# A change to a kernel

A Trainium2 kernel in raw Bass. Each change is traced through the code before it is run; then its result is given, and at the end why.

## The inputs

From the reference program:

~~~python
D_MODEL = 1024
BATCH = 1
SEQ = 256
DEPTH = 2
N_EVEN = (DEPTH + 1) // 2
N_ODD = DEPTH // 2
D_A = D_MODEL // 2
D_B = D_MODEL // 2
CONV_A = 31
CONV_B = 3
D_IN_EVEN = 2 * D_A + 3 * D_B
D_RNN = D_MODEL
RNN_BLOCK = 256
RNN_HEADS = D_RNN // RNN_BLOCK
CONV_C = 4
LRU_C = 8.0
N_EXPERTS = 16
N_EXPERT_GROUPS = 4
EXPERTS_PER_GROUP = N_EXPERTS // N_EXPERT_GROUPS
TOP_K = 2
D_EXPERT = D_MODEL
MOE_BLOCK = 128
LN_EPS = 1e-5
ALPHA = (2.0 * DEPTH) ** 0.25
BETA = (8.0 * DEPTH) ** -0.25
HEAD_DIM = 64
A_HEADS = 4
IDX_HEADS = 8
IDX_DIM = 64
DSA_TOPK_MAX = 256
DSA_IDX_SCALE = (IDX_HEADS ** -0.5) * (IDX_DIM ** -0.5)
B_HEADS = 4
MOBA_BLOCK = 256
MOBA_TOPK = 3
MOBA_Q_CHUNK = 64
C_HEADS = 8
Q_BLOCK = 128
D_FF = 2816
ROPE_THETA = 10000.0
RMS_EPS = 1e-6
A_WIDTH = A_HEADS * HEAD_DIM
B_WIDTH = B_HEADS * HEAD_DIM
C_WIDTH = C_HEADS * HEAD_DIM
MIX_WIDTH = A_WIDTH + B_WIDTH + C_WIDTH
IN_WIDTH = sum(IN_SIZES)
_drawn_inputs = setup_inputs
def setup_inputs(seed=0):
    out = dict(first_inputs(seed))
    for name, value in second_inputs(seed + 1).items():
        if name != "x":
            out[name + "_2"] = value
    return out
def setup_inputs(seed=0):
    import zlib
    import numpy as np
    out = dict(_drawn_inputs(seed))
    spreads = {}
    factors = {'even_a_ln_g': 2.682,
     'even_a_ln_b': 2.754,
     'odd_b_gate_a': 7.209,
     'odd_b_gate_x': 6.414,
     'a_q_norm_2': 6.952,
     'a_k_norm_2': 7.623,
     'b_q_norm_2': 7.714,
     'b_k_norm_2': 7.604,
     'c_q_norm_2': 6.119,
     'c_k_norm_2': 6.311}
    for name, (base, spread) in spreads.items():
        noise = np.random.default_rng([zlib.crc32(name.encode()), seed]).standard_normal(out[name].shape)
        drawn = base * np.exp(spread * noise) if base else spread * noise
        out[name] = __import__('jax').numpy.asarray(drawn.astype(out[name].dtype))
    for name, factor in factors.items():
        out[name] = (out[name] * factor).astype(out[name].dtype)
    return out
~~~

## The kernel

This version passes the check below. Parts that the changes do not touch are left out, as marked.

~~~python
from contextlib import ExitStack
import concourse.bass as bass
from concourse import mybir
ALU = mybir.AluOpType
ACT = mybir.ActivationFunctionType
AX = mybir.AxisListType.X
F32 = mybir.dt.float32
F32R = mybir.dt.float32r
I32 = mybir.dt.int32
P = 128
SEQ = 256
TB = SEQ // P
D = 1024
KC = D // P
SLOT = 2048
RAW_SLOTS = 6
SPLIT_SLOTS = 3
AHEAD = 3
DEPTH = 2
# ... lines 20 to 23 left out
CONV_A = 31
CONV_B = 3
EVEN_IN = 2560
# ... lines 27 to 30 left out
EVEN_GROUPS = (0, 1, 3, 4, 2)
# ... lines 32 to 34 left out
NE = 16
NG = 4
EPG = NE // NG
CAP = 64
ROUNDS = SEQ // CAP
MOE_ROWS = 4
MOE_Q = KC // MOE_ROWS
MOE_CHUNKS = 3 * MOE_Q
# ... lines 43 to 48 stand in the diff
MOE_RAW_AT = MOE_OWN_AT + MOE_OWN
MOE_XT_AT = MOE_RAW_AT + RAW_SLOTS // 2
MOE_SLOTS = MOE_XT_AT + 1
D_FF = 2816
# ... lines 53 to 56 left out
HD = 64
IN_WIDTH = 3792
IN_COLS = 474
# ... lines 60 to 64 left out
NORM_FIRST = (0, 5, 13)
# ... lines 66 to 77 left out
OUT_CHUNKS = KC // 2
C_EVEN_IN = 0
C_EVEN_OUT = C_EVEN_IN + 2 * (EVEN_IN // 512)
# ... lines 81 to 102 left out
class N:
    def __init__(self, base, *terms):
        self.base = base + sum(r * k for r, k in terms if isinstance(r, int))
        self.terms = tuple((r, k) for r, k in terms if not isinstance(r, int))
    def __add__(self, n):
        return N(self.base + n, *self.terms)
    def __sub__(self, n):
        return self + (-n)
    def times(self, m):
        return N(self.base * m, *[(r, k * m) for r, k in self.terms])
    def plus(self, reg, k):
        if isinstance(reg, int):
            return self + reg * k
        return N(self.base, *self.terms, (reg, k))
    @property
    def v(self):
        out = self.base
        for r, k in self.terms:
            out = r * k + out
        return out
# ... lines 123 to 128 left out
def build_program(nc, A, out):
    ctx = ExitStack()
    with ctx:
        base = (nc.sbuf_base + 63) // 64 * 64
# ... lines 133 to 141 left out
        def sem(name):
            return ctx.enter_context(nc.semaphore(name))
        raw_base = place[0]
        raw = [at(f"raw{i}", [P, SLOT]) for i in range(RAW_SLOTS)]
        split_base = place[0]
        w_hi = [at(f"w_hi{i}", [P, SLOT], F32R) for i in range(SPLIT_SLOTS)]
        w_lo = [at(f"w_lo{i}", [P, SLOT], F32R) for i in range(SPLIT_SLOTS)]
# ... lines 149 to 154 left out
        tri_strict = at("tri_strict", [P, P])
        slot_ids = at("slot_ids", [P, P])
        earlier = at("earlier", [P, 4, 4])
# ... lines 158 to 162 left out
        ropeC = at("ropeC", [P, TB, HD])
        ropeS = at("ropeS", [P, TB, HD])
# ... lines 165 to 188 left out
        count_i = at("count_i", [P, 1], I32)
# ... lines 190 to 211 left out
        lru_t = at("lru_t", [P, 4, SEQ])
# ... lines 213 to 218 left out
        xc = at("xc", [P, KC, SEQ])
        whole_xT = nc.alloc_sbuf_tensor_at("whole_xT", [P, KC, SEQ], F32, offset=place[0])
        lru_i = at("lru_i", [P, KC, SEQ])
# ... lines 222 to 230 left out
        hid = at("hid", [P, 512])
        xe = [xe_first, at("xe1", [P, KC, 2 * CAP])]
        heT = at("heT", [P, KC, CAP])
# ... lines 234 to 243 left out
        top2 = at("top2", [P, TB, NE])
# ... lines 245 to 248 left out
        pos = at("pos", [P, TB, NE])
        gate = at("gate", [P, TB, NE])
        count_max = at("count_max", [P, 1])
# ... lines 252 to 254 left out
        own = [at(f"moe_own{i}", [P, MOE_ROWS * D]) for i in range(MOE_OWN)]
# ... lines 256 to 258 left out
        moe_ring = over("moe_split", SPLIT_SLOTS, split_base) + own + over("moe_raw", RAW_SLOTS // 2, raw_base) + over("moe_xt", 1, xt_base)
# ... lines 260 to 276 left out
        QK = at("QK", [P, TB, 2560])
# ... lines 278 to 308 left out
        acc = ctx.enter_context(nc.psum_tensor("acc", [P, 4, 512], F32))
        W = ctx.enter_context(nc.psum_tensor("W", [P, 4, 512], F32))
        landed = [sem(f"landed{i}") for i in range(RAW_SLOTS)]
        hi_ready = sem("hi_ready")
# ... lines 313 to 318 stand in the diff
        vec_ps = sem("vec_ps")
        vecs_ok = sem("vecs_ok")
        wr_ok = sem("wr_ok")
        xt_ps, xt_hi_s, xt_lo_s = sem("xt_ps"), sem("xt_hi_s"), sem("xt_lo_s")
        tm_act = sem("tm_act")
        vec_in = sem("vec_in")
        ln_in = sem("ln_in")
        ln_mv, ln_std, ln_rs = sem("ln_mv"), sem("ln_std"), sem("ln_rs")
        ln_acc0, ln_raw, ln_turned, ln_copied = sem("ln_acc0"), sem("ln_raw"), sem("ln_turned"), sem("ln_copied")
        ln_x0 = sem("ln_x0")
        x_ready = sem("x_ready")
        ev = {n: sem("ev_" + n) for n in ("pad", "a", "bx", "tp", "tr", "product", "summed", "conv", "back", "mv", "std", "an", "an_ps", "silu", "done")}
        od = {n: sem("od_" + n) for n in ("pad", "tp", "tr", "xc", "gates_in", "gates", "ri", "nla", "exp", "m2", "sqrt", "done", "sp", "sp2")}
# ... lines 332 to 339 stand in the diff
        rm = {n: sem("rm_" + n) for n in ("std", "rs", "xd", "acc0", "x0", "x1a", "row", "row_in")}
        ff = {n: sem("ff_" + n) for n in ("first", "gate", "sg", "h", "hT")}
        mx = {n: sem("mx_" + n) for n in ("in", "sq", "ss", "std", "copied", "blank", "qkp", "qkd", "dup", "qkt", "qkta", "is", "relu",
                                          "bias", "wide", "decay", "decay_sb", "z", "ln", "s", "sb", "p", "t", "te", "o", "at", "cg", "ib")}
        ov = [{n: sem(f"ov{i}_" + n) for n in ("landed", "free", "tensor", "scalar", "vector")} for i in range(DEPTH)]
        stored = sem("stored")
# ... lines 346 to 348 left out
        def split_slot(c):
            return c.base % SPLIT_SLOTS
        def landed_count(c):
            return N(16 * (c.base // RAW_SLOTS + 1), *[(r, 16 * (k // RAW_SLOTS)) for r, k in c.terms])
        def moe_count(layer, m):
            slot = m % MOE_SLOTS
# ... lines 355 to 360 stand in the diff
        def ring_freed(layer, slot):
            return MOE_LAYER * layer + MOE_LAYER - 1 - (MOE_LAYER - 1 - slot) % MOE_SLOTS + 1
        OV_STEPS = {"tensor": ("gathered", "turned", "hidden_turned", "added"),
# ... lines 364 to 396 left out
        def vec(name, i):
            return vecs[:, VEC_AT[name] + i:VEC_AT[name] + i + 1]
# ... lines 399 to 403 left out
        def rotate(eng, src_at, dst_at, heads, scratch, between=None):
            w = heads * HD
            src = proj[:, :, src_at:src_at + w].rearrange("p b (h d) -> p b h d", d=HD)
            dst = QK[:, :, dst_at:dst_at + w].rearrange("p b (h d) -> p b h d", d=HD)
# ... lines 408 to 419 left out
        def _(sp):
            def load(c, src, shape, after_moe=None):
                if after_moe is not None:
                    sp.wait_ge(moe_used, raw_freed(after_moe, slot_of(c)))
                if c.terms or c.base >= RAW_SLOTS:
                    sp.wait_ge(lo_ready, (c - (RAW_SLOTS - 1)).v)
                k, n = shape
                dst = part(raw[slot_of(c)], k * n)
                if len(dst.shape) == 2:
                    dst = dst.rearrange("p (k n) -> p k n", k=k)
# ... lines 430 to 436 stand in the diff
                        if RAW_SLOTS <= i < RAW_SLOTS + whole:
# ... lines 438 to 443 stand in the diff
            def out_pairs(c0, w, order):
                for i in range(OUT_CHUNKS):
                    load(c0 + i, rows(w, order[2 * i] * P, 2, 0, D), (2, D))
            def weight_rows(layer, m):
                e, i, q = m // MOE_CHUNKS, m % MOE_CHUNKS // MOE_Q, m % MOE_Q
                return A[("moe_w1", "moe_w3", "moe_w2")[i]][layer, e, MOE_ROWS * P * q:MOE_ROWS * P * (q + 1), :].rearrange("(p k) n -> p k n", k=MOE_ROWS)
# ... lines 450 to 453 left out
                sp.dma_start(ahead_half[:], src[:, 2, 0:512]).then_inc(ahead_in, 16)
            def fetch_shared_rows(layer, mixer_done):
                src = weight_rows(layer, MOE_AHEAD)
# ... lines 457 to 462 stand in the diff
                src = weight_rows(layer, m)
# ... lines 464 to 469 stand in the diff
                    for k in range(MOE_ROWS):
                        sp.dma_start(dst[:, k], src[:, k]).then_inc((moe_last[m - MOE_LAYER] + [moe_landed[slot]])[k], 16)
                else:
                    sp.dma_start(dst, src).then_inc(moe_landed[slot], 16)
            def moe(layer, c_end, mixer_done, last_own_free, region_free):
                def last_split(m):
                    return max(c_end - (c_end - 1 - i) % RAW_SLOTS for i in (2 * (m - MOE_RAW_AT), 2 * (m - MOE_RAW_AT) + 1))
                first, second, third = sorted(range(MOE_RAW_AT, MOE_XT_AT), key=last_split)
                sp.wait_ge(lo_ready, last_split(first))
                fetch(layer, first)
                fetch_free_rows(layer)
                if layer == 0:
                    sp.wait_ge(lo_ready, last_split(second))
                    fetch(layer, second)
                sp.wait_ge(*last_own_free)
# ... lines 485 to 497 stand in the diff
                for m in range(MOE_OWN_AT):
                    fetch(layer, m)
                sp.wait_ge(rt["logits"], layer + 1)
                for m in range(MOE_XT_AT, MOE_SLOTS):
                    fetch(layer, m)
                for m in range(MOE_SLOTS, MOE_LAYER):
                    sp.wait_ge(moe_used, MOE_LAYER * layer + m - MOE_SLOTS + 1)
                    fetch(layer, m)
# ... lines 506 to 516 left out
            def ffn(c0, l, which):
# ... lines 518 to 548 left out
                with sp.Fori(1, (FF_GROUPS - 1) // 2) as i:
                    for t in range(2):
                        c = (c0 + (2 + 3 * t)).plus(i, 6)
                        up(wg, c, i * 2 + (t + 1))
# ... lines 553 to 562 stand in the diff
            for i, name in enumerate(("odd_w_gate_a", "odd_w_gate_x")):
                sp.dma_start(gate_w[i][:].rearrange("p (k n) -> p k n", k=8), A[name].rearrange("a h (c p) j -> p (a h c) j", p=P)).then_inc(od["gates_in"], 16)
            sp.wait_ge(moe_used, ring_freed(0, MOE_RAW_AT - 2))
            fetch(1, MOE_RAW_AT - 2)
            projection(N(C_ODD_IN), A["odd_w_in"][0], 2 * D // 512, 512, 3, order=ODD_GROUPS, whole=2)
# ... lines 568 to 584 left out
        def _(pool):
# ... lines 586 to 603 left out
            pool.dma_start(wr[:], A["w_router"].rearrange("(k p) e -> p k e", p=P)).then_inc(small_in, 16)
            pool.dma_start(br[:], A["b_router"].partition_broadcast(P)).then_inc(small_in, 16)
            for l in range(DEPTH):
                for i, name in enumerate(("ln1_g", "ln1_b")):
                    pool.dma_start(expert_gain[:, l, i, :].rearrange("p (h k) -> p h k", k=MOE_ROWS),
                                   A[name][l].rearrange("(h p k) -> p h k", p=P, k=MOE_ROWS)).then_inc(small_in, 16)
# ... lines 610 to 616 stand in the diff
            g.affine_select(tri_strict[:], tri_strict[:], [[1, P]], ALU.is_gt, 0.0, base=0, channel_multiplier=-1)
            g.affine_select(earlier[:], earlier[:], [[1, 4], [-1, 4]], ALU.is_gt, 0.0, base=0, channel_multiplier=0)
            g.drain().then_inc(consts, 1)
            def layer_norm(layer):
                pool.wait_ge(me["ga"], NE * (layer + 1))
                load_ln(2 * layer)
                pool.wait_ge(x_ready, 2 * layer + 2)
                load_ln(2 * layer + 1)
            def rest(c):
                pool.wait_ge(hi_ready, c + 1)
                pool.wait_ge(lo_ready, c)
                g.tensor_tensor(w_lo[c % SPLIT_SLOTS][:], raw[c % RAW_SLOTS][:], w_hi[c % SPLIT_SLOTS][:].bitcast(F32),
                                ALU.subtract).then_inc(lo_ready, 1)
# ... lines 630 to 632 left out
            g.tensor_tensor(u_even[:, :, 1536:2048], u_even[:, :, 1536:2048], u_even[:, :, 2048:2560],
                            ALU.mult).then_inc(ev["bx"], 1)
            for c in POOL_RESTS[2:]:
                rest(c)
# ... lines 637 to 651 stand in the diff
                    src = A[name][bass.ds(l, 1)].rearrange("a d -> (a d)").partition_broadcast(P)
                    pool.dma_start(head_gain[:, i, :], src).then_inc(mx["in"], 16)
                for i, name in enumerate(("c_q_norm_2", "c_k_norm_2")):
                    for r in range(2):
                        pool.dma_start(c_gain[r * HD:(r + 1) * HD, i:i + 1], A[name][bass.ds(l, 1)].rearrange("a d -> d a")).then_inc(mx["in"], 16)
# ... lines 657 to 672 left out
        def _(act):
            s = nc.scalar
            def split(c, cols=SLOT, after_moe=None):
                if after_moe is not None:
                    act.wait_ge(moe_used, MOE_LAYER * (after_moe + 1))
                act.wait_ge(landed[slot_of(c)], landed_count(c).v)
                if c.terms or c.base >= SPLIT_SLOTS:
                    act.wait_ge(used, (c - (SPLIT_SLOTS - 1)).v)
                s.activation(part(w_hi[split_slot(c)], cols), part(raw[slot_of(c)], cols), ACT.Copy).then_inc(hi_ready, 1)
            def turned(call, gain, b):
# ... lines 683 to 708 left out
            def block_root(layer, b):
                act.wait_ge(ln_mv, 3 * layer + b + 2)
                s.activation(std[:, b:b + 1], mv[:, b, 1:2], ACT.Sqrt, bias=lneps[:]).then_inc(ln_std, 1)
            def upper(q, src):
                s.activation(xT_hi[:, 2 * q:2 * q + 2, :], src.rearrange("p (a t) -> p a t", a=2), ACT.Copy).then_inc(xt_hi_s, 1)
            for q in range(2):
                act.wait_ge(xt_ps, q + 1)
                s.activation(first_xT[:, 2 * q:2 * q + 2, :], W[:, q, :].rearrange("p (a t) -> p a t", a=2), ACT.Copy).then_inc(ln_copied, 1)
            for q in range(2, 4):
# ... lines 718 to 724 stand in the diff
            split(N(2))
            act.wait_ge(ev["pad"], 1)
            def columns(j):
                act.wait_ge(used, C_EVEN_IN + 2 * j + 2)
# ... lines 729 to 732 left out
            def channels(i):
                act.wait_ge(ev["tp"], i + 1)
                for kk in range(2):
                    c = 2 * i + kk
                    dst = (aT[:, c % 4, CONV_A - 1:], bxT[:, c % 4, CONV_B - 1:], bbT[:, c % 4, :])[c // 4]
# ... lines 738 to 780 left out
            for i in range(2):
                act.wait_ge(ev["an_ps"], i + 1)
                for kk in range(2):
                    c = 2 * i + kk
                    last = s.activation(a2[:, c, :], W[:, 2 + i, kk * SEQ:(kk + 1) * SEQ], ACT.Silu,
                                        bias=vec("even_a_ln_b", c), scale=vec("even_a_ln_g", c))
# ... lines 787 to 795 left out
            def experts(layer):
# ... lines 797 to 801 left out
                for b in range(TB):
                    last = s.activation(xp[:, b].rearrange("q (h k p) -> q h k p", h=MOE_Q, k=MOE_ROWS),
                                        x[:, b].rearrange("q (h p k) -> q h k p", h=MOE_Q, k=MOE_ROWS), ACT.Identity,
                                        bias=nmr[:, b:b + 1], scale=rstd[:, b:b + 1])
                last.then_inc(me["xp"], 1)
                def tokens(pair, half, bank):
                    act.wait_ge(me["ga"], NE * layer + 2 * pair + half + 1)
                    for kc in range(4 * half, 4 * half + 4):
                        last = s.activation(xe[pair % 2][:, kc, :], W[:, bank, 2 * CAP * (kc % 4):2 * CAP * (kc % 4 + 1)], ACT.Identity,
                                            bias=expert_gain[:, layer, 1, kc:kc + 1], scale=expert_gain[:, layer, 0, kc:kc + 1])
# ... lines 812 to 865 left out
            def columns(j):
                act.wait_ge(used, C_ODD_IN + 2 * j + 2)
                for b in range(TB):
                    dst = (u_rec, u_gate)[j // 2][:, j % 2, b, :]
                    last = s.activation(dst, W[:, (2 * j + b) % 4, :], ACT.Copy)
                last.then_inc(tm_act, 1)
            def recurrent(i):
                act.wait_ge(od["tp"], i + 1)
                s.activation(xrT[:, 2 * i:2 * i + 2, CONV_C - 1:], acc[:, i, :].rearrange("p (a t) -> p a t", a=2), ACT.Copy).then_inc(od["tr"], 1)
            def gelu(i):
                act.wait_ge(od["tp"], 4 + 2 * (i // 2 + 1))
                s.activation(yT[:, 2 * i:2 * i + 2, :], W[:, i % 2, :].rearrange("p (a t) -> p a t", a=2), ACT.Gelu_apprx_tanh).then_inc(od["tr"], 1)
# ... lines 878 to 884 stand in the diff
                s.activation(lru_a[:], lru_r[:, own], ACT.Exp, scale=-1.0)
                s.activation(lru_t[:], lru_r[:, own], ACT.Tanh).then_inc(od["exp"], 1)
            def gain(h):
                act.wait_ge(od["m2"], h + 1)
                s.activation(lru_t[:], lru_t[:], ACT.Sqrt).then_inc(od["sqrt"], 1)
# ... lines 890 to 969 left out
            def mixer(l, c0):
# ... lines 971 to 979 left out
                def evict(j, last=False):
# ... lines 981 to 983 left out
                    for b in range(TB):
                        done = s.activation(proj[:, b, IN_COLS * j:IN_COLS * (j + 1)], W[:, (2 * j + b) % 4, 0:IN_COLS],
# ... lines 986 to 1044 left out
                def exponentials(u):
# ... lines 1046 to 1048 left out
                    for i in range(4):
                        s.activation(Sb[:, u % 2, i, 0:n], W[:, 2 * (u % 2) + i // 2, (i % 2) * n:(i % 2 + 1) * n], ACT.Exp,
                                     bias=amax[:, u, i:i + 1], accum_out=asum[:, u, i:i + 1])
# ... lines 1052 to 1104 left out
        def _(dve):
            v = nc.vector
            def rest(c, cols=SLOT):
                dve.wait_ge(hi_ready, (c + 1).v)
                v.tensor_tensor(part(w_lo[split_slot(c)], cols), part(raw[slot_of(c)], cols),
                                part(w_hi[split_slot(c)], cols).bitcast(F32), ALU.subtract).then_inc(lo_ready, 1)
            def turned(call, gain, b):
# ... lines 1112 to 1148 left out
            def norm_blocks(layer, first, second=x_ready):
                def sums(b):
                    return acc[:, 2 * b:2 * b + 2, :].rearrange("p a n -> p (a n)")
                for b, done in ((0, first), (1, second)):
# ... lines 1153 to 1165 left out
                    v.drain().then_inc(done, 1)
            v.memset(zeros[:].bitcast(F32), 0.0)
            v.memset(lneps[:], LN_EPS)
            v.memset(rmeps[:], RMS_EPS)
            v.memset(onec[:], 1.0)
            v.memset(aT[:, :, 0:CONV_A - 1], 0.0)
# ... lines 1172 to 1177 stand in the diff
                v.tensor_tensor(xT_lo[:, 2 * q:2 * q + 2, :], src.rearrange("p (a t) -> p a t", a=2), xT_hi[:, 2 * q:2 * q + 2, :].bitcast(F32),
                                ALU.subtract).then_inc(xt_lo_s, 1)
# ... lines 1180 to 1186 stand in the diff
            def convolve(first, last_tap):
                for k in range(first, last_tap):
                    for c in range(4 if k >= CONV_A_PE else 2):
                        tap = vec("even_a_dw", 4 * k + c)
# ... lines 1191 to 1230 left out
            v.tensor_tensor(xT_lo[:, 4:8, :], b_sums, xT_hi[:, 4:8, :].bitcast(F32), ALU.subtract).then_inc(ev["done"], 1)
# ... lines 1232 to 1253 left out
            v.tensor_tensor(xT_lo[:, 0:4, :], a2[:], xT_hi[:, 0:4, :].bitcast(F32), ALU.subtract).then_inc(ev["done"], 1)
# ... lines 1255 to 1257 left out
            def top_ranks(values, both, out, n, groups):
                shape = [P, groups, n, n]
                other, own = values.unsqueeze(2).to_broadcast(shape), values.unsqueeze(3).to_broadcast(shape)
# ... lines 1261 to 1289 left out
            def experts(layer):
# ... lines 1291 to 1310 left out
                v.drain().then_inc(rt["chosen"], 1)
                v.tensor_tensor(chosen[:], prob[:], top2[:], ALU.mult)
                v.drain()
                v.tensor_reduce(rsum[:], chosen[:], AX, ALU.add)
                v.drain()
# ... lines 1316 to 1329 stand in the diff
                    for b in range(TB):
                        v.scalar_tensor_tensor(x[:, b, :], x[:, b, :], mv[:, b, 0:1], lng[:], ALU.subtract, ALU.mult)
                    v.drain()
                    for b in range(TB):
                        v.scalar_tensor_tensor(x[:, b, :], x[:, b, :], rstd[:, b:b + 1], lnb[:], ALU.mult, ALU.add)
                    v.drain().then_inc(x_ready, 1)
                def pick_tokens(e):
                    for b in range(TB):
                        last = v.tensor_scalar(pick[e % 4][:, b, :], slot_ids[:], pos[:, b, e:e + 1], None, ALU.is_equal)
# ... lines 1339 to 1344 stand in the diff
                        dve.wait_ge(me["pt"], one - 1)
                        pick_tokens(e + 3)
                    if layer == 0 and e == 1:
                        softplus()
                    dve.wait_ge(moe_used, MOE_LAYER * layer + MOE_CHUNKS * e + 2 * MOE_Q)
                    dve.wait_ge(me["sg"], one)
                    v.tensor_tensor(hid[:], W[:, 1, :], gated[:], ALU.mult).then_inc(me["h"], 1)
# ... lines 1352 to 1388 left out
            for q in range(4):
                dve.wait_ge(xt_hi_s, turned_already(N(2)) + q + 1)
                own = slice(2 * q, 2 * q + 2)
# ... lines 1392 to 1402 left out
                dve.sem_inc(od["xc"], 1)
            def halves_of(first, n):
                own = slice(first, first + n)
# ... lines 1406 to 1409 left out
                v.tensor_tensor(xT_lo[:, own], xc[:, own], xT_hi[:, own].bitcast(F32), ALU.subtract).then_inc(od["done"], 1)
            def recurrence(h, first=(), second=()):
                own = slice(4 * h, 4 * h + 4)
# ... lines 1413 to 1419 stand in the diff
                dve.wait_ge(od["exp"], h + 1)
                v.tensor_tensor(xc[:, own], lru_a[:], lru_a[:], ALU.mult)
                v.drain()
                v.scalar_tensor_tensor(lru_t[:].rearrange("p a t -> p (a t)"), xc[:, own].rearrange("p a t -> p (a t)"), 1.0,
                                       lru_t[:].rearrange("p a t -> p (a t)"), ALU.add, ALU.mult).then_inc(od["m2"], 1)
# ... lines 1425 to 1431 stand in the diff
                v.drain()
                dve.wait_ge(od["tr"], 6 + 2 * h)
            c = N(C_ODD_IN)
            for k in range(3, 6):
                rest(c + k)
            dve.wait_ge(od["tr"], 2)
            convolve(0)
            rest(c + 6)
            dve.wait_ge(od["tr"], 4)
# ... lines 1441 to 1446 left out
            halves_of(4, 2)
            halves_of(6, 2)
            rest(c + 11)
# ... lines 1450 to 1457 stand in the diff
                v.scalar_tensor_tensor(x[:, 0, :], sums[:, 0:2, :].rearrange("p a n -> p (a n)"), scale, x[:, 0, :], ALU.mult, ALU.add)
                v.drain().then_inc(rm["x0"], 1)
            def add_second(count, sums=acc):
                scale = half_root[:, 1:2] if sums is acc else 1.0
# ... lines 1462 to 1465 left out
                v.drain().then_inc(x_ready, 1)
# ... lines 1467 to 1528 left out
            def mixer(l, c0):
# ... lines 1530 to 1538 left out
                def normalise(r, between=None):
                    at0, n = NORM_REGIONS[r]
                    own = slice(NORM_FIRST[r], NORM_FIRST[r] + n)
# ... lines 1542 to 1544 left out
                    for b in range(TB):
                        heads = proj[:, b, at0:at0 + n * HD]
                        dst = heads if r < 2 else QK[:, b, 1536:2560]
# ... lines 1548 to 1584 left out
                def finish(u):
# ... lines 1586 to 1589 left out
                    for r in range(2):
                        dst = attn[:, b, 256 * grp:256 * (grp + 1)].rearrange("p (a r d) -> p r a d", r=2, d=HD)[:, r]
# ... lines 1592 to 1720 left out
        def _(pe):
# ... lines 1722 to 1738 left out
            def idle_products(n, bank, blocks=4):
                for _ in range(n):
                    t.matmul(bank[:, 0:P * blocks].rearrange("p (a k) -> p a k", a=blocks), zeros[:],
                             zeros[:].unsqueeze(1).to_broadcast([P, blocks, P]), start=True, stop=True)
            def exact(out, a_hi, a_lo, b_hi, b_lo, first, last):
# ... lines 1744 to 1757 stand in the diff
                                     hi[:, SLOT // 4 * k:SLOT // 4 * k + n], lo[:, SLOT // 4 * k:SLOT // 4 * k + n], kc == 0, kc == KC - 1)
                last.then_inc(used, 1)
            def into_acc(c, kn, a_hi, a_lo, first, final, ends=None, midway=None, sums=acc):
                pe.wait_ge(lo_ready, (c + 1).v)
                hi, lo = w_hi[split_slot(c)], w_lo[split_slot(c)]
                steps = [(k, b) for b in range(TB) for k in range(kn)] if final else [(k, b) for k in range(kn) for b in range(TB)]
                for k, b in steps:
# ... lines 1765 to 1770 left out
                    for n in range(2):
                        cols = slice(k * D + 512 * n, k * D + 512 * (n + 1))
                        last = t.matmul(sums[:, 2 * b + n, :], a_lo(k)[:, tok], hi[:, cols], start=False, stop=sp_)
                    if ends is not None and (k, b) == (kn - 1, 0):
                        last.then_inc(ends, 1)
# ... lines 1776 to 1793 stand in the diff
                    col = (0, 1536, 1024)[c // 4] + (c % 4) * P
                    for b in range(TB):
                        last = t.transpose(bank[:, kk * SEQ + b * P:kk * SEQ + (b + 1) * P], u_even[:, b, col:col + P], ident[:])
                last.then_inc(ev["tp"], 1)
            def whole_chunk():
# ... lines 1799 to 1804 stand in the diff
            whole_chunk()
            even_columns(0, 1)
            pe.wait_ge(vec_in, VEC_LOADS * 16)
            for i, names in enumerate(VEC_SETS):
# ... lines 1809 to 1875 left out
            def scatter(done, first=False, ends=None):
                for b in range(TB):
                    for n in range(2):
                        half = slice(CAP * n, CAP * (n + 1))
# ... lines 1880 to 1884 left out
            def row_halves(bank, stationary, kc, *weights):
                for n in range(2):
                    last = t.matmul(W[CAP * n:CAP * (n + 1), bank, :], stationary[:, kc, :], weights[n],
                                    start=(kc == 0), stop=(kc == KC - 1))
                return last
            def halves(bank, stationary, kc, weights, at0):
                return row_halves(bank, stationary, kc, weights[:, at0:at0 + 512], weights[:, at0 + 512:at0 + 1024])
# ... lines 1892 to 1901 left out
            def experts(layer):
# ... lines 1903 to 1915 left out
                last.then_inc(rt["logits"], 1)
                idle_products(12, W[:, 0, :])
                pe.wait_ge(rt["chosen"], i + 1)
# ... lines 1919 to 1927 stand in the diff
                gather_pair(0, 0, 3)
                gather_pair(0, 1, 2)
                def chunk(m, bank, stationary, q):
                    if m == MOE_AHEAD:
                        pe.wait_ge(ahead_in, 96 * (layer + 1))
                        upper, lower = picks[1][:].rearrange("p a b t -> p (a b t)"), ahead_half[:]
                        row_halves(bank, stationary, MOE_ROWS * q, ahead_row[:, 0:512], ahead_row[:, 512:])
                        second = xe[1][:].rearrange("p k t -> p (k t)")
# ... lines 1936 to 1941 stand in the diff
                            pe.wait_ge(moe_last[m - MOE_LAYER][k], 16 * (layer + 1))
                        elif by_row >= 0 or k == 0:
                            pe.wait_ge(moe_landed[m % MOE_SLOTS], moe_count(layer, m))
                        last = halves(bank, stationary, MOE_ROWS * q + k, moe_ring[m % MOE_SLOTS], k * D)
                    return last.then_inc(moe_used, 1)
# ... lines 1947 to 1956 left out
                for e in range(NE):
# ... lines 1958 to 1960 left out
                    for q in range(MOE_Q):
                        pe.wait_ge(me["xe"], NE * layer + 2 * (e // 2) + q + 1)
                        chunk(m + q, 0, tokens, q)
                        if q == 0 and e:
                            add_expert(e - 1)
                        if q == 0 and e == 1:
                            pe.wait_ge(me["pick"], NE * layer + 4)
# ... lines 1968 to 1973 stand in the diff
                        pair = e // 2 + 1
                        pe.wait_ge(me["pick"], NE * layer + 2 * pair + 2)
                        pe.wait_ge(me["xe"], NE * layer + e + 2)
# ... lines 1977 to 2085 left out
            def ffn(c0, h0, call, norm_count, midway=None):
# ... lines 2087 to 2117 left out
                def up(c, n, first=False):
                    order = ((0, 0), (1, 0), (0, 1), (1, 1)) if first else ((0, 0), (0, 1), (1, 0), (1, 1))
                    if first and call.base == 4:
                        first_gates(c)
                        order = order[2:]
# ... lines 2123 to 2158 left out
            def mixer(l, c0):
# ... lines 2160 to 2239 left out
                def scores(u):
# ... lines 2241 to 2248 left out
                    for h in (0, 1, 2, 3):
# ... lines 2250 to 2254 left out
                        if grp >= 2:
                            half = slice(HD * (h % 2), HD * (h % 2 + 1))
# ... lines 2257 to 2320 left out
SMALL_LOADS = 2 + 2 * DEPTH
# ... lines 2322 to 2329 left out
    arrays, A = {}, {}
# ... lines 2331 to 2333 left out
        A[name] = nc.dram_tensor(f"in_{name}", a.shape, mybir.dt.from_np(a.dtype), kind="ExternalInput").ap()
# ... lines 2335 to 2338 left out
~~~

## The check

Each version is built for the chip and then run in the instruction-level simulator with its race detector on. The run must end, and the outputs must be finite and agree with the reference within bounds. A version can fail by a data race, a semaphore race, a deadlock, NaN or inf, wrong values, a read of memory that it has not written, or a refusal by the build. The simulator fills memory that was never written with NaN and refuses most reads of bytes that still belong to an earlier tile.

## Change 1, to the kernel above

~~~diff
--- before.py
+++ after.py
@@ -43,6 +43,7 @@
 MOE_LAYER = NE * MOE_CHUNKS
 MOE_BY_ROW = 3
 MOE_AHEAD = 5
+MOE_EARLY = 1
 MOE_OWN = 3
 MOE_SPLIT_AT = 0
 MOE_OWN_AT = MOE_SPLIT_AT + SPLIT_SLOTS
@@ -313,6 +314,9 @@
         lo_ready = sem("lo_ready")
         used = sem("used")
         x_in = sem("x_in")
+        x_rest = sem("x_rest")
+        half_hi = sem("half_hi")
+        half_lo = sem("half_lo")
         small_in = sem("small_in")
         consts = sem("consts")
         ident_ok = sem("ident_ok")
@@ -332,8 +336,7 @@
         rt = {n: sem("rt_" + n) for n in ("sums", "logits", "max", "exp", "chosen", "ranks", "ready")}
         me = {n: sem("me_" + n) for n in ("xp", "pick", "ga", "xe", "pt", "pte", "sg", "h", "tr", "hT", "y", "sc")}
         ahead_in = sem("ahead_in")
-        rope_in = sem("rope_in")
-        causal_ok = sem("causal_ok")
+        early_in = sem("early_in")
         moe_landed = [sem(f"moe_landed{i}") for i in range(MOE_SLOTS)]
         moe_last = [[sem(f"moe_last{i}_{k}") for k in range(MOE_ROWS - 1)] for i in range(MOE_BY_ROW)]
         moe_used = sem("moe_used")
@@ -355,6 +358,8 @@
             a_layer = len(range(slot, MOE_LAYER, MOE_SLOTS))
             if slot == MOE_AHEAD:
                 return 16 * (layer * (a_layer - 1) + m // MOE_SLOTS)
+            if slot == MOE_OWN_AT:
+                return 16 * (layer * (a_layer + 1) + m // MOE_SLOTS + 1)
             return 16 * (layer * a_layer + m // MOE_SLOTS + 1)
         def raw_freed(layer, i):
             return ring_freed(layer, MOE_RAW_AT + i // 2)
@@ -430,7 +435,7 @@
                 sp.dma_start(dst, src).then_inc(landed[slot_of(c)], 16)
             def rows(w, r0, k, c0, n):
                 return w[r0:r0 + k * P, c0:c0 + n].rearrange("(k p) n -> p k n", p=P)
-            def projection(c0, w, groups, n, first=0, after_moe=None, order=range(KC), whole=0):
+            def projection(c0, w, groups, n, first=0, after_moe=None, order=range(KC), whole=0, second=None):
                 for j in range(first, groups):
                     for half in range(2):
                         i = 2 * j + half
@@ -438,6 +443,8 @@
                             sp.wait_ge(used, (c0 + (i - RAW_SLOTS + 1)).v)
                         load(c0 + i, rows(w, 512 * half, 4, n * order[j], n), (4, n),
                              None if i >= RAW_SLOTS else after_moe)
+                        if i == 0 and second is not None:
+                            second()
             def out_projection(c0, w):
                 for i, k in enumerate(OUT_ORDER):
                     load(c0 + i, rows(w, k * P, 1, 0, D), (1, D))
@@ -457,6 +464,13 @@
                 sp.wait_ge(*mixer_done)
                 sp.dma_start(xe[1][:].rearrange("p k t -> p (k t)"), src[:, 1]).then_inc(ahead_in, 16)
                 sp.dma_start(picks[1][:].rearrange("p a b t -> p (a b t)"), src[:, 2, 512:]).then_inc(ahead_in, 16)
+            def fetch_hidden_row(layer):
+                src = weight_rows(layer, MOE_EARLY)
+                sp.dma_start(hid[:], src[:, 3, 0:512]).then_inc(early_in, 16)
+                sp.dma_start(heT[:].rearrange("p k t -> p (k t)"), src[:, 3, 512:]).then_inc(early_in, 16)
+            def fetch_rows(layer, m, first, n):
+                dst = moe_ring[m % MOE_SLOTS][:].rearrange("p (k n) -> p k n", k=MOE_ROWS)
+                sp.dma_start(dst[:, first:first + n], weight_rows(layer, m)[:, first:first + n]).then_inc(moe_landed[m % MOE_SLOTS], 16)
             def fetch(layer, m):
                 slot = m % MOE_SLOTS
                 dst = moe_ring[slot][:].rearrange("p (k n) -> p k n", k=MOE_ROWS)
@@ -464,6 +478,11 @@
                 if m == MOE_AHEAD:
                     sp.dma_start(dst[:, 3], src[:, 3]).then_inc(ahead_in, 16)
                     sp.dma_start(dst[:, 0:3], weight_rows(layer, m + MOE_SLOTS)[:, 0:3]).then_inc(ahead_in, 16)
+                elif m == MOE_EARLY:
+                    sp.dma_start(dst[:, 0:3], src[:, 0:3]).then_inc(moe_landed[slot], 16)
+                    sp.dma_start(dst[:, 3], weight_rows(layer, m + MOE_SLOTS)[:, 3]).then_inc(early_in, 16)
+                elif m == MOE_EARLY + MOE_SLOTS:
+                    sp.dma_start(dst[:, 0:3], src[:, 0:3]).then_inc(moe_landed[slot], 16)
                 elif m == MOE_AHEAD + MOE_SLOTS:
                     sp.dma_start(dst[:, 3], src[:, 3]).then_inc(moe_landed[slot], 16)
                 elif m >= MOE_LAYER - MOE_BY_ROW:
@@ -485,13 +504,19 @@
                 fetch(layer, MOE_RAW_AT - 1)
                 if layer:
                     fetch_shared_rows(layer, mixer_done)
+                    fetch_rows(layer, MOE_OWN_AT, 3, 1)
                     sp.wait_ge(lo_ready, last_split(second))
                     fetch(layer, second)
                 if layer == 0:
                     fetch(layer, MOE_RAW_AT - 2)
                     fetch_shared_rows(layer, mixer_done)
+                    fetch_hidden_row(layer)
                 sp.wait_ge(*region_free)
-                fetch(layer, MOE_OWN_AT)
+                if layer:
+                    fetch_rows(layer, MOE_OWN_AT, 0, 3)
+                    fetch_hidden_row(layer)
+                else:
+                    fetch(layer, MOE_OWN_AT)
                 sp.wait_ge(lo_ready, last_split(third))
                 fetch(layer, third)
                 sp.wait_ge(used, c_end)
@@ -553,10 +578,13 @@
                         up(wu, c + 1, i * 2 + (t + 1))
                         down(c + 2, i * 2 + t)
                 down(c0 + (FF_CHUNKS - 1), FF_GROUPS - 1)
-            sp.dma_start(x[:], A["x"].rearrange("a (b p) d -> p (a b) d", p=P)).then_inc(x_in, 16)
-            projection(N(C_EVEN_IN), A["even_w_in"][0], EVEN_IN // 512, 512, order=EVEN_GROUPS, whole=1)
+            x_rows = A["x"].rearrange("a (b p) d -> p (a b) d", p=P)
+            def other_features():
+                sp.dma_start(x[:, :, 512:], x_rows[:, :, 512:]).then_inc(x_rest, 16)
+            sp.dma_start(x[:, :, 0:512], x_rows[:, :, 0:512]).then_inc(x_in, 16)
+            projection(N(C_EVEN_IN), A["even_w_in"][0], EVEN_IN // 512, 512, order=EVEN_GROUPS, whole=1, second=other_features)
             out_pairs(N(C_EVEN_OUT), A["even_w_out"][0], EVEN_ORDER)
-            moe(0, C_EVEN_OUT + OUT_CHUNKS, (ev["done"], 1), (ev["tp"], 6), (ev["done"], 2))
+            moe(0, C_EVEN_OUT + OUT_CHUNKS, (ev["back"], 1), (ev["tp"], 6), (ev["done"], 2))
             projection(N(C_ODD_IN), A["odd_w_in"][0], 3, 512, after_moe=0, order=ODD_GROUPS)
             more_rounds(0, crowded(sp, 0))
             sp.wait_ge(moe_used, ring_freed(0, MOE_RAW_AT - 1))
@@ -610,7 +638,7 @@
             g.memset(tri[:], 1.0)
             g.memset(tri_strict[:], 1.0)
             g.memset(earlier[:], 1.0)
-            g.iota(slot_ids[:].rearrange("p (h s) -> p h s", h=2), [[0, 2], [1, CAP]], base=0,
+            g.iota(slot_ids[:].rearrange("p (h s) -> p h s", h=2), [[0, 2], [1, CAP]], base=1,
                    channel_multiplier=0, allow_small_or_imprecise_dtypes=True)
             g.drain()
             g.affine_select(tri[:, 0:P], tri[:, 0:P], [[1, P]], ALU.is_ge, 0.0, base=0, channel_multiplier=-1)
@@ -637,15 +665,15 @@
             for layer in range(DEPTH):
                 layer_norm(layer)
             pool.wait_ge(moe_used, MOE_LAYER + MOE_AHEAD + 1)
-            pool.dma_start(ropeC[:], A["rope_cos"].rearrange("(b p) d -> p b d", p=P)).then_inc(rope_in, 16)
-            pool.dma_start(ropeS[:], A["rope_sin"].rearrange("(b p) d -> p b d", p=P)).then_inc(rope_in, 16)
+            pool.dma_start(ropeC[:], A["rope_cos"].rearrange("(b p) d -> p b d", p=P)).then_inc(small_in, 16)
+            pool.dma_start(ropeS[:], A["rope_sin"].rearrange("(b p) d -> p b d", p=P)).then_inc(small_in, 16)
             g.memset(causal[:], 0.0)
             g.drain()
             for b in range(TB):
                 g.affine_select(causal[:, b, :], causal[:, b, :], [[-1, SEQ]], ALU.is_ge, -BIG, base=b * P,
                                 channel_multiplier=1)
-            g.drain().then_inc(causal_ok, 1)
-            pool.wait_ge(rope_in, 32)
+            g.drain().then_inc(consts, 1)
+            pool.wait_ge(small_in, (SMALL_LOADS + 2) * 16)
             for l in range(DEPTH):
                 pool.wait_ge(x_ready, (N(X_LAYERS - 1, (l, 3))).v)
                 for i, name in enumerate(("a_q_norm_2", "a_k_norm_2", "b_q_norm_2", "b_k_norm_2")):
@@ -718,7 +746,9 @@
                 act.wait_ge(xt_ps, q + 1)
                 upper(q, W[:, q, :])
             act.sem_inc(hi_ready, 1)
-            split(N(1))
+            act.wait_ge(landed[1], 16)
+            s.activation(w_hi[1][:, 0:SLOT // 2], raw[1][:, 0:SLOT // 2], ACT.Copy).then_inc(half_hi, 1)
+            s.activation(w_hi[1][:, SLOT // 2:], raw[1][:, SLOT // 2:], ACT.Copy).then_inc(hi_ready, 1)
             act.drain()
             for q in range(2):
                 upper(q, first_xT[:, 2 * q:2 * q + 2, :].rearrange("p a t -> p (a t)"))
@@ -878,7 +908,7 @@
             def gates(i):
                 act.wait_ge(od["gates"], i + 1)
                 s.activation(lru_r[:, i, :], acc[:, i % 4, 0:SEQ], ACT.Sigmoid, bias=vec("odd_b_gate_a", i))
-                s.activation(lru_i[:, i, :], acc[:, i % 4, SEQ:2 * SEQ], ACT.Sigmoid, bias=vec("odd_b_gate_x", i)).then_inc(od["ri"], 1)
+                s.activation(lru_i[:, (i + 4) % KC, :], acc[:, i % 4, SEQ:2 * SEQ], ACT.Sigmoid, bias=vec("odd_b_gate_x", i)).then_inc(od["ri"], 1)
             def decay(h):
                 own = slice(4 * h, 4 * h + 4)
                 act.wait_ge(od["nla"], h + 1)
@@ -1172,6 +1202,7 @@
             v.memset(bxT[:, :, 0:CONV_B - 1], 0.0)
             v.drain().then_inc(ev["pad"], 1)
             dve.wait_ge(x_in, 16)
+            dve.wait_ge(x_rest, 16)
             dve.sem_inc(x_ready, 1)
             def lower(q, src, count):
                 dve.wait_ge(xt_hi_s, count)
@@ -1180,7 +1211,10 @@
             lower(2, W[:, 2, :], 1)
             lower(3, W[:, 3, :], 2)
             dve.sem_inc(lo_ready, 1)
-            rest(N(1))
+            for i, split_half in enumerate(((half_hi, 1), (hi_ready, 2))):
+                own = slice(SLOT // 2 * i, SLOT // 2 * (i + 1))
+                dve.wait_ge(*split_half)
+                v.tensor_tensor(w_lo[1][:, own], raw[1][:, own], w_hi[1][:, own].bitcast(F32), ALU.subtract).then_inc(lo_ready if i else half_lo, 1)
             for q in range(2):
                 lower(q, first_xT[:, 2 * q:2 * q + 2, :].rearrange("p a t -> p (a t)"), 3 + q)
             rest(N(2))
@@ -1316,14 +1350,10 @@
                 v.reciprocal(rsum[:], rsum[:])
                 v.drain()
                 v.tensor_tensor(gate[:], chosen[:], rsum[:].unsqueeze(2).to_broadcast(wide), ALU.mult)
-                dve.wait_ge(rt["ranks"], i + 1)
+                dve.wait_ge(rt["ranks"], 2 * i + 1)
                 v.scalar_tensor_tensor(pos[:, :, 0:NE], W[:, 1, 0:TB * NE].rearrange("p (b e) -> p b e", b=TB), 1.0, top2[:],
                                        ALU.add, ALU.mult)
-                v.tensor_reduce(count_max[:], W[:, 1, TB * NE:(TB + 1) * NE], AX, ALU.max)
-                v.drain()
-                v.tensor_scalar(pos[:, :, 0:NE], pos[:, :, 0:NE], -1.0, None, ALU.add)
-                v.tensor_copy(count_i[:], count_max[:])
-                v.drain().then_inc(rt["ready"], 1)
+                v.drain()
                 def normalise_x():
                     v.tensor_scalar(alpha_ident[:], ident[:], ALPHA, None, ALU.mult)
                     dve.wait_ge(ln_in, 64 * layer + 32)
@@ -1339,6 +1369,11 @@
                     last.then_inc(me["pick"], 1)
                 for e in range(2):
                     pick_tokens(e)
+                dve.wait_ge(rt["ranks"], 2 * i + 2)
+                v.tensor_reduce(count_max[:], acc[:, 1, 0:NE], AX, ALU.max)
+                v.drain()
+                v.tensor_copy(count_i[:], count_max[:])
+                v.drain().then_inc(rt["ready"], 1)
                 for e in range(NE):
                     one = NE * layer + e + 1
                     if 0 < e < NE - 3:
@@ -1413,7 +1448,8 @@
                 v.drain()
                 dve.wait_ge(od["ri"], 4 * h + 4)
                 v.tensor_tensor(lru_r[:, own], lru_r[:, own], sp8[:, own].unsqueeze(2).to_broadcast([P, 4, SEQ]), ALU.mult).then_inc(od["nla"], 1)
-                v.tensor_tensor(lru_i[:, own], lru_i[:, own], xc[:, own], ALU.mult)
+                turned_own = slice(4 * (1 - h), 4 * (2 - h))
+                v.tensor_tensor(lru_i[:, turned_own], lru_i[:, turned_own], xc[:, own], ALU.mult)
                 v.drain()
                 for c in first:
                     rest(c)
@@ -1425,7 +1461,7 @@
                 for c in second:
                     rest(c)
                 dve.wait_ge(od["sqrt"], h + 1)
-                v.tensor_tensor(lru_t[:], lru_t[:], lru_i[:, own], ALU.mult)
+                v.tensor_tensor(lru_t[:], lru_t[:], lru_i[:, turned_own], ALU.mult)
                 v.drain()
                 for c in range(4 * h, 4 * h + 4):
                     v.tensor_tensor_scan(lru_r[:, c, :], lru_a[:, c - 4 * h, :], lru_t[:, c - 4 * h, :], 0.0, ALU.mult, ALU.add)
@@ -1450,8 +1486,8 @@
             layer_norm_router(1, C_ODD_OUT + OUT_CHUNKS)
             experts(1)
             norm_blocks(1, rm["x0"])
-            dve.wait_ge(causal_ok, 1)
-            dve.wait_ge(rope_in, 32)
+            dve.wait_ge(consts, 2)
+            dve.wait_ge(small_in, (SMALL_LOADS + 2) * 16)
             def add_first(call, sums=acc):
                 scale = half_root[:, 0:1] if sums is acc else 1.0
                 dve.wait_ge(rm["acc0"], call.v)
@@ -1744,14 +1780,19 @@
                 t.matmul(out, a_hi, b_hi, start=first, stop=False)
                 t.matmul(out, a_hi, b_lo, start=False, stop=False)
                 return t.matmul(out, a_lo, b_hi, start=False, stop=last)
-            def half_group(c0, j, half, n, turned=None):
+            def half_group(c0, j, half, n, turned=None, upper_rows=None):
                 c = c0 + (2 * j + half)
-                pe.wait_ge(lo_ready, (c + 1).v)
+                if upper_rows is None:
+                    pe.wait_ge(lo_ready, (c + 1).v)
+                else:
+                    pe.wait_ge(*upper_rows)
                 if turned is not None:
                     pe.wait_ge(xt_lo_s, turned)
                 hi, lo = w_hi[split_slot(c)], w_lo[split_slot(c)]
                 for k in range(4):
                     kc = 4 * half + k
+                    if upper_rows is not None and k == 2:
+                        pe.wait_ge(lo_ready, (c + 1).v)
                     for b in range(TB):
                         tok = slice(b * P, (b + 1) * P)
                         last = exact(W[:, (2 * j + b) % 4, 0:n], xT_hi[:, kc, tok], xT_lo[:, kc, tok],
@@ -1776,18 +1817,23 @@
                     if midway is not None and (k, b) == (0, 1):
                         midway()
                 last.then_inc(used, 1)
-            pe.wait_ge(ident_ok, 1)
-            pe.wait_ge(x_ready, 1)
-            for q in range(4):
+            def turn_features(q):
                 for kk in range(2):
                     k = 2 * q + kk
                     for b in range(TB):
                         last = t.transpose(W[:, q, kk * SEQ + b * P:kk * SEQ + (b + 1) * P], x[:, b, k * P:(k + 1) * P], ident[:])
                 last.then_inc(xt_ps, 1)
+            pe.wait_ge(ev["pad"], 1)
+            idle_products(6, W[:, 3, :])
+            pe.wait_ge(ident_ok, 1)
+            pe.wait_ge(x_in, 16)
+            for q in range(2):
+                turn_features(q)
+            idle_products(4, W[:, 3, :])
             def even_columns(j, half):
                 if j >= 2 and half == 0:
                     pe.wait_ge(tm_act, j - 1)
-                half_group(N(C_EVEN_IN), j, half, 512, (2, 4)[j] if j < 2 else None)
+                half_group(N(C_EVEN_IN), j, half, 512, (2, 4)[j] if j < 2 else None, (half_lo, 1) if (j, half) == (0, 1) else None)
             def turn_channels(i, bank):
                 for kk in range(2):
                     c = 2 * i + kk
@@ -1799,6 +1845,10 @@
                 pe.wait_ge(landed[0], 16)
                 pe.wait_ge(ln_copied, 2)
                 for kc in range(4):
+                    if kc == 2:
+                        pe.wait_ge(x_rest, 16)
+                        for q in range(2, 4):
+                            turn_features(q)
                     for b in range(TB):
                         last = t.matmul(W[:, b, :], first_xT[:, kc, b * P:(b + 1) * P], raw[0][:, 512 * kc:512 * (kc + 1)], start=(kc == 0), stop=False)
                 last.then_inc(used, 1)
@@ -1919,9 +1969,9 @@
                 ones = tri[:, P:2 * P]
                 t.matmul(W[:, 1, 0:NE], tri_strict[:], top2[:, 0, :], start=True, stop=True)
                 t.matmul(W[:, 1, NE:2 * NE], ones, top2[:, 0, :], start=True, stop=False)
-                t.matmul(W[:, 1, NE:2 * NE], tri_strict[:], top2[:, 1, :], start=False, stop=True)
-                t.matmul(W[:, 1, 2 * NE:3 * NE], ones, top2[:, 0, :], start=True, stop=False)
-                t.matmul(W[:, 1, 2 * NE:3 * NE], ones, top2[:, 1, :], start=False, stop=True).then_inc(rt["ranks"], 1)
+                t.matmul(W[:, 1, NE:2 * NE], tri_strict[:], top2[:, 1, :], start=False, stop=True).then_inc(rt["ranks"], 1)
+                t.matmul(acc[:, 1, 0:NE], ones, top2[:, 0, :], start=True, stop=False)
+                t.matmul(acc[:, 1, 0:NE], ones, top2[:, 1, :], start=False, stop=True).then_inc(rt["ranks"], 1)
                 idle_products(6, W[:, 0, :])
                 pe.wait_ge(me["pick"], NE * layer + 2)
                 pe.wait_ge(me["xp"], layer + 1)
@@ -1936,6 +1986,12 @@
                         row_halves(bank, stationary, MOE_ROWS * q + 1, second[:, 0:512], second[:, 512:])
                         row_halves(bank, stationary, MOE_ROWS * q + 2, lower, upper)
                         return halves(bank, stationary, MOE_ROWS * q + 3, moe_ring[m % MOE_SLOTS], 3 * D).then_inc(moe_used, 1)
+                    if m == MOE_EARLY:
+                        pe.wait_ge(moe_landed[m % MOE_SLOTS], moe_count(layer, m))
+                        pe.wait_ge(early_in, 48 * (layer + 1))
+                        for k in range(MOE_ROWS - 1):
+                            halves(bank, stationary, MOE_ROWS * q + k, moe_ring[m % MOE_SLOTS], k * D)
+                        return row_halves(bank, stationary, MOE_ROWS * q + 3, hid[:], heT[:].rearrange("p k t -> p (k t)")).then_inc(moe_used, 1)
                     for k in range(MOE_ROWS):
                         by_row = MOE_BY_ROW + m - MOE_LAYER
                         if by_row >= 0 and k < MOE_ROWS - 1:
@@ -1968,6 +2024,8 @@
                             gather_pair(1, 0, 3)
                         if q == 0 and e == NE - 1:
                             add_residual()
+                    if e == 0:
+                        pe.wait_ge(rt["ready"], layer + 1)
                     for q in range(MOE_Q):
                         chunk(m + MOE_Q + q, 1, tokens, q)
                     if 0 < e < NE - 2:
~~~

### Trace

1. Hunks in order.
- MOE_EARLY = 1; new semaphores x_rest, half_hi, half_lo, early_in; rope_in and causal_ok removed.
- moe_count counts one more load per layer for slot MOE_OWN_AT.
- projection gains `second`; new fetch_hidden_row (hid, heT) and fetch_rows; fetch gets cases for m = 1 and m = 11.
- moe() loads row 3 of slot 3 early in layer 1 and hid/heT in both layers. x loads in halves. Layer 0 mixer_done becomes ev["back"].
- slot_ids starts at 1. The rope loads increment small_in and the causal mask increments consts.
- ACT and DVE split chunk 1 in halves. lru_i halves are swapped.
- pos loses its -1; the count moves to acc bank 1, with two rt["ranks"] increments.
- PE: half waits, idle products, transposes in two parts, a chunk case for m = 1, and a wait on rt["ready"].

2. Constants. MOE_Q = 8/4 = 2, MOE_CHUNKS = 6, MOE_LAYER = 96. The slots are 0-2 split, 3-5 own, 6-8 raw, 9 xt, so MOE_SLOTS = 10.

3. Slot 3 counts. m = 3, 13, ..., 93 is ten chunks. m = 93 is by row, but its row k = 3 goes to moe_landed[3], one increment of 16. Layer 0 ends at 160. In layer 1, m = 3 comes in two DMAs: 160 + 32 = 192. moe_count gives 16*(11 + 0 + 1) = 192; m = 13 gives 208 and m = 93 gives 16*(11+9+1) = 336 = 160 + 176. In layer 0, m = 3 gives 16. The counts match. Could the early layer 1 increment meet a layer 0 wait? It is issued behind the layer 1 mixer wait, when PE has passed those waits.

4. Slot 1. For m = 1: rows 0:3 add 16 to moe_landed[1], and row 3 of chunk 11 adds 16 to early_in. hid and heT add 32, so a layer adds 48, and PE waits `early_in, 48 * (layer + 1)`. For m = 11: rows 0:3 only, issued after moe_used >= 2, when chunk 1 is finished; its row 3 already sits in slot 1 and nothing overwrites it, since chunk 1 takes its own row 3 from hid/heT. moe_count for m = 11 is 32, two increments. m = 91 is below 93, so it is ordinary. PE passed early_in at m = 1, which covers row 3 for m = 11.

5. Arithmetic of chunk 1. It is called with q = 1: kc = 4, 5, 6 from the ring, and kc = 7 from `row_halves(..., hid[:], heT...)`. hid has 512 columns and heT 8*64 = 512; they hold columns 0:512 and 512:1024 of row 3. kc = 7 carries stop. Correct.

6. Can hid or heT be overwritten before chunk 1 reads it? ACT's Silu writes `gated`, which is hid, after `moe_used, ... + MOE_Q` = 2 chunks, when chunk 1 is done; DVE writes hid after `moe_used, ... + 2 * MOE_Q` = 4 chunks. heT comes from the transpose of hid, later still. Closed on that side.

7. Are hid and heT free when the DMA writes them? Layer 1 waits region_free first. Layer 0 relies on ev["back"] >= 1, and so do xe[1] and picks[1], which previously relied on ev["done"] >= 1. The lines that increment ev["back"] and the overlay of these buffers on the even mixer are left out. This stays open without evidence of a fault.

8. x in halves. SP issues x[0:512], chunk 0, x[512:], chunk 1. PE waits x_in 16, then turns q = 0, 1 (features 0-511) into W banks 0, 1. Inside whole_chunk, before kc = 2, it waits x_rest 16 and turns q = 2, 3 (features 512-1023) into banks 2, 3. The open accumulation groups are in banks 0 and 1, so the starts in 2 and 3 clear none of their bits; the Trainium skill's PSUM page confines that clearing to one bank. ACT has copied banks 0, 1 before (`ln_copied, 2`). DVE waits both x_in and x_rest before x_ready.

9. Idle products. The first six read zeros; DVE writes zeros first and then `v.drain().then_inc(ev["pad"], 1)`, on which PE waits. The bank is 3, written again by q = 3 only later, in PE order, before xt_ps reaches 4. No reader is active. Does a cycle arise? ACT's xt_ps 3 needs PE in whole_chunk, which needs ln_copied 2, issued from xt_ps 2. No cycle.

10. Chunk 1 halves. ACT: half_hi = 1, then hi_ready 1 -> 2. DVE: half_hi 1, half_lo 1, hi_ready 2, lo_ready 1 -> 2. PE reads columns 512*k: k = 0, 1 are in the first half, covered by half_lo, and k = 2 waits lo_ready >= 2. xt_lo_s >= 2 is still waited and covers kc 4-7. raw[1] is reloaded by chunk 7, which waits lo_ready >= 2, after both DVE reads. Fine.

11. Positions. pos = (rank + 1)*top2 is 1..64 for chosen tokens in the first round and 0 otherwise; slot_ids holds 1..64 in both halves, so 0 matches nothing. Rank 0 matches id 1, the first column, as before. A drain stands between the pos write and pick_tokens. Later rounds are left out; a shift by CAP would be insensitive to the common offset.

12. Ranks. The first increment follows the third matmul, the last into W bank 1; DVE reads bank 1 at 2i+1 while PE writes acc bank 1. That is a different bank, so no collision. The second group gives the sum over both token blocks, formerly columns 32:48. DVE reads acc[:, 1, 0:NE] after 2i+2. Who writes acc bank 1 next? add_expert(0), at e = 1. PE waits `rt["ready"], layer + 1` in e = 0, and ready follows the read and a drain. Does this deadlock? DVE reaches ready after two picks and the ranks, none of which needs an expert chunk. Was acc free earlier? PE wrote it after rt["chosen"], which comes after the norm work on DVE. count_i is written before ready, so the register readers are safe.

13. small_in. Six first loads give 96; the rope loads take it to 128, and `(SMALL_LOADS + 2) * 16` = 128. Can they satisfy an earlier wait for 96? Pool issues them after moe_used >= 102, in the experts of layer 1, when DVE has passed the wait for 96. consts: 1, then 2 after the mask; the DVE waits for 2. The DMA page requires the full count, and 128 is the full count of all eight.

14. lru_i. ACT writes index (i+4)%8: i = 0..3 go to 4..7 and i = 4..7 to 0..3. DVE for h = 0 uses slice(4, 8), for h = 1 slice(0, 4). Both the multiply by xc and the multiply into lru_t use turned_own. Consistent. ri >= 4h+4 covers each. The swap frees the upper half after h = 0, apparently for row 3 of slot 3; the arguments of the layer 1 moe() call and the offset of own are left out, so the bytes cannot be compared.

15. Weighing. Each printed count, bank and wait closes. The riskiest new accesses are the early DMAs into hid/heT/xe[1] behind ev["back"] and row 3 of moe_own0 before region_free; if either failed it would be a data race. The riskiest printed access, acc bank 1, is closed by `pe.wait_ge(rt["ready"], layer + 1)`. The forecast is a pass.

Verdict before the run: it passes the check (chance of passing: 77 in 100).

### Result

The version passed the check. It also gave the right result on a Trainium2 chip.

## Why change 1 passed

A near version failed with a data race:

~~~text
PsumBankConflict: PSUM bank conflict (core 0): DVE READ(W) and the earlier PE WRITE(W) both use PSUM bank 5, partitions 0-31, and nothing orders them: the earlier instruction is PE instruction #462 and engine DVE is only synchronized with PE instructions through #460.
Prior Instruction I-6607 :  PE Matmult out=[dt.float32@W_set+544:[[2048, 128], [1, 16]]] in=[dt.float32@top2_139_set+16:[[32, 128], [1, 16]], dt.float32@tri_64_set+128:[[256, 128], [1, 128]]] start_tensor_calc=False stop_tensor_calc=True tile_size=(128, 128) tile_position=(0, 0)  update:S[rt_ranks]++1
[cut]
~~~

From that version to this one:

~~~diff
--- before.py
+++ after.py
@@ -1371,5 +1371,5 @@
                     pick_tokens(e)
                 dve.wait_ge(rt["ranks"], 2 * i + 2)
-                v.tensor_reduce(count_max[:], W[:, 1, TB * NE:(TB + 1) * NE], AX, ALU.max)
+                v.tensor_reduce(count_max[:], acc[:, 1, 0:NE], AX, ALU.max)
                 v.drain()
                 v.tensor_copy(count_i[:], count_max[:])
@@ -1971,6 +1971,6 @@
                 t.matmul(W[:, 1, NE:2 * NE], ones, top2[:, 0, :], start=True, stop=False)
                 t.matmul(W[:, 1, NE:2 * NE], tri_strict[:], top2[:, 1, :], start=False, stop=True).then_inc(rt["ranks"], 1)
-                t.matmul(W[:, 1, 2 * NE:3 * NE], ones, top2[:, 0, :], start=True, stop=False)
-                t.matmul(W[:, 1, 2 * NE:3 * NE], ones, top2[:, 1, :], start=False, stop=True).then_inc(rt["ranks"], 1)
+                t.matmul(acc[:, 1, 0:NE], ones, top2[:, 0, :], start=True, stop=False)
+                t.matmul(acc[:, 1, 0:NE], ones, top2[:, 1, :], start=False, stop=True).then_inc(rt["ranks"], 1)
                 idle_products(6, W[:, 0, :])
                 pe.wait_ge(me["pick"], NE * layer + 2)
~~~

The weakest place is the early use of the ranks. DVE now waits `2 * i + 1` and reads `W[:, 1, 0:TB * NE]` for `pos`, while PE may still be running the two count matmuls. In this version those go to `acc[:, 1, 0:NE]`, so the last rank write to W bank 1 is the matmul that carries the first `rt["ranks"]` increment.

The near version put the counts in `W[:, 1, 2 * NE:3 * NE]`. Its message names a PE matmul with output `W_set+544`, that is 512 + 32, column 32 of W bank 1, reading `top2` + 16 and the ones. This is the second count matmul, #462. DVE is ordered only through #460, the matmul with the first increment. Columns 0:32 and 32:48 are disjoint, yet both lie in PSUM bank 5. The message names only a DVE read of W; the `pos` read is the likely one.

The rule comes from the message and from the Trainium skill's page "PSUM — Partial Sum Buffer": two engines may not access one bank and quadrant at once, even at different addresses. The count read waits `2 * i + 2`, and PE waits `rt["ready"], layer + 1` in `e == 0`, before `add_expert(0)` is called.

The trace in hindsight. Step 12 decided it: it gave the rank read and the count matmuls different banks, and it closed the later reuse of acc with the wait on `rt["ready"]`. The words "0 otherwise" in step 11 are inexact: a chosen token of rank 64 or more has a `pos` of 65 or more, which also matches no id in the first round.

Step 7 rested on left-out lines: the increments of `ev["back"]` and the overlay of `hid`, `heT`, `xe[1]` and `picks[1]`. Step 14 left the layer 1 arguments of `moe()` and the offset of `own` open. The clean simulator run shows no race there in the run made. The correct chip run agrees with it but proves no ordering. In step 12 the claim that acc was free earlier, and the body of `add_expert`, also rest on lines not printed.

To carry over. When one semaphore increment is split so that a VectorE read can start earlier, check that every TensorE write left behind the first increment targets another PSUM bank or quadrant than that read, or is ordered after the read, as by a wait; disjoint columns do not help.
